# A change to a kernel

A Trainium2 kernel in raw Bass. Each change is traced through the code before it is run; then its result is given, and at the end why.

## The inputs

From the reference program:

~~~python
D_MODEL = 1024
BATCH = 1
SEQ = 256
DEPTH = 2
N_MIXERS = 2
SSM_EXPAND = 2
D_INNER = SSM_EXPAND * D_MODEL
HEAD_DIM = 64
N_SSM_HEADS = D_INNER // HEAD_DIM
N_GROUPS = 4
HEADS_PER_GROUP = N_SSM_HEADS // N_GROUPS
D_STATE = 128
SSM_CONV = 4
CONV_DIM = D_INNER + 2 * N_GROUPS * D_STATE
IN_PROJ_DIM = 2 * D_INNER + 2 * N_GROUPS * D_STATE + N_SSM_HEADS
CHUNK = 128
CF_KERNEL = 31
N_MEM = 256
XA_HEADS = 4
XA_HEAD_DIM = D_MODEL // XA_HEADS
D_FF = 2816
FFN_CONV = 3
EPS = 1e-6
_first_inputs = first_inputs
_narrow_inputs = first_inputs
PLE_DIM = 256
D_FF_2 = 4 * D_MODEL
NORM_EPS = 1e-6
ROPE_THETA = 500000.0
ROPE_FRACTION = 4
Q_BLOCK = 128
SB_HEADS = 8
SB_HEAD_DIM = 64
DIFF_HEADS = 4
DIFF_HEAD_DIM = 64
DIFF_V_DIM = 2 * DIFF_HEAD_DIM
SB_WIDTH = SB_HEADS * SB_HEAD_DIM
DIFF_QK_WIDTH = DIFF_HEADS * 2 * DIFF_HEAD_DIM
DIFF_V_WIDTH = DIFF_HEADS * DIFF_V_DIM
EVEN_IN_WIDTH = 3 * SB_WIDTH + 2 * DIFF_QK_WIDTH + DIFF_V_WIDTH
MOBA_HEADS = 16
MOBA_BLOCK = 256
def setup_inputs(seed=0):
    out = dict(first_inputs(seed))
    for name, value in second_inputs(seed + 1).items():
        if name != "x":
            out[name + "_2"] = value
    for name, value in third_inputs(seed + 2).items():
        if name != "x":
            out[name + "_3"] = value
    return out
def setup_inputs(seed=0):
    import zlib
    import numpy as np
    out = dict(_drawn_inputs(seed))
    spreads = {}
    factors = {'diff_lam_q1_2': 3.185,
     'diff_lam_k1_2': 2.752,
     'diff_lam_q2_2': 4.681,
     'diff_lam_k2_2': 3.238,
     'ple_norm_2': 2.827,
     'attn_norm_w_3': 4.043,
     'hg_lower_bound_3': 3.491,
     'hg_out_norm_w_3': 5.549,
     'mla_q_norm_w_3': 8.0,
     'mla_kv_norm_w_3': 8.0,
     'ffn_norm_w_3': 3.725,
     'router_group_b_3': 31.192,
     'router_expert_b_3': 8.0,
     'final_norm_w_3': 7.839}
    for name, (base, spread) in spreads.items():
        noise = np.random.default_rng([zlib.crc32(name.encode()), seed]).standard_normal(out[name].shape)
        drawn = base * np.exp(spread * noise) if base else spread * noise
        out[name] = __import__('jax').numpy.asarray(drawn.astype(out[name].dtype))
    for name, factor in factors.items():
        out[name] = (out[name] * factor).astype(out[name].dtype)
    return out
~~~

## The kernel

This version passes the check below. Parts that the changes do not touch are left out, as marked.

~~~python
import math
from contextlib import ExitStack
import numpy as np
import concourse.bass as bass
from concourse import mybir
F32 = mybir.dt.float32
I32 = mybir.dt.int32
ACT = mybir.ActivationFunctionType
ALU = mybir.AluOpType
AX = mybir.AxisListType
P = 128
T = 256
D = 1024
DC = D // P
# ... lines 15 to 25 left out
CF_K = 31
BIG = 1e30
BLOCKS_MOE = 4
BLOCK_SHARE = 0.50388
LINEARS = [
    ("ssm_x", 8, 12, 1), ("ssm_z", 8, 8, 1), ("ssm_out", 16, 4, 1),
    ("xa_k0", 8, 4, 1), ("xa_v0", 8, 4, 1), ("xa_q0", 8, 4, 1), ("xa_o0", 8, 4, 1),
    ("ffn_in0", 8, 22, 1), ("ffn_out0", 22, 4, 1),
    ("pw1", 8, 8, 1), ("pw2", 8, 4, 1),
    ("xa_k1", 8, 4, 1), ("xa_v1", 8, 4, 1), ("xa_q1", 8, 4, 1), ("xa_o1", 8, 4, 1),
# ... lines 36 to 44 stand in the diff
]
LIN = {name: (chunks, pairs, share) for name, chunks, pairs, share in LINEARS}
def whole(*names):
    return [(name, p) for name in names for p in range(LIN[name][1])]
SSM_X = (8, 9, 10, 11, 0, 1, 2, 3, 4, 5, 6, 7)
# ... lines 50 to 65 stand in the diff
MLP_SWEEP = 3
MLP_WHOLE = 4
def in_blocks(name, p):
    return name[:3] == "ff2" or (name[:3] == "ff1" and p >= MLP_WHOLE)
FFN_OUT_WHOLE = 3
def through_blocks(name, p):
    if name == "brb" or name == "bra" and p < 3:
        return True
    return name[:6] == "ffn_in" and p > 2 and p % 6 != 2 or name[:7] == "ffn_out" and p < FFN_OUT_WHOLE
_turns = [0] * NB
_bank = 0
_unit = 0
for _name, _p in ORDER:
# ... lines 79 to 101 left out
    ("dt_b", 32), ("A_log", 32), ("inv2", 1), ("inv3", 1),
]:
    VEC[_name] = _at
    _at += _n
NVEC = _at
CON = {"ident": 0, "ones": 128, "upto": 256, "from": 384, "cmask": 512, "iota": 896, "eps": 960, "order": 961, "late": 969, "share": 1033}
NCON = 1161
NORMS = [("mem", 8), ("ln", 8), ("qn", 3), ("kn", 2)]
NORM = {}
_at = 0
# ... lines 112 to 118 stand in the diff
    return unit_of(name, p, LIN[name][0] - 1) + 1
def bank_of(name, p):
    return BANK_AT[name, p]
class Own:
    def __init__(self, eng, sem):
        self.eng, self.sem, self.n = eng, sem, 0
    def __call__(self, ins):
        self.n += 1
        ins.then_inc(self.sem, 1)
    def wait(self):
# ... lines 129 to 147 left out
sq_pair sq_sum pre_stat pre_std xg_ready h_ready x_final
mem1_ready swept_conv swept_gate conv_mm conv_out
part_done second_in second_std hn_gate block_ready""".split()
def program(nc, io):
    with ExitStack() as ctx:
# ... lines 153 to 158 left out
        A = sb("arena", [P, ARENA, T])
# ... lines 160 to 168 left out
        sem = {n: ctx.enter_context(nc.semaphore(n)) for n in SEMS}
# ... lines 170 to 185 left out
        def tiles(base):
            return lambda t: A[:, base + t, :]
# ... lines 188 to 193 left out
        mix = tiles(MIX)
# ... lines 195 to 204 left out
        def half_pe(pe, name, p, m, src, tokens=False, ready=None):
            chunks, pairs, share = LIN[name]
            b, turn = bank_of(name, p), TURN_AT[name, p]
            if m == 0 and turn:
                pe.wait_ge(evac[b], turn)
            half = slice(m * P, m * P + P)
            for kc in range(chunks):
                u = unit_of(name, p, kc)
                if m == 0 and kc % 8 == 0 and p % share == 0:
                    pe.wait_ge(arrived[u % SLOTS], 16 * (u // SLOTS + 1))
                if ready and m == 0:
                    ready(pe, kc)
                w = W[:, u % SLOTS, kc % 8 if share == 1 else p % share * chunks + kc, :]
                l, r = (src(kc)[:, half], w) if tokens else (w[:, half], src(kc))
                mm = nc.tensor.matmul(PB[b][:, m * T:m * T + T], l, r, start=(kc == 0), stop=(kc == chunks - 1))
                if m == 1 and (kc % 8 == 7 or kc == chunks - 1):
                    mm.then_inc(sem["part_done"] if (name, p) in PART_AT else sem["unit_used"], 1)
        def linear_pe(pe, name, src, tokens=False, ready=None):
            for p in range(LIN[name][1]):
                for m in range(2):
                    half_pe(pe, name, p, m, src, tokens, ready if p == 0 else None)
# ... lines 226 to 238 left out
        PRE = {name: n for n, name in enumerate((
            "b1_0_in", "gate", "b1_0_mix", "xa_in0", "xa_out0", "ff_in0", "ff_out0", "b1_1_in", "b1_1_mix", "xa_in1", "xa_out1", "ff_in1",
            "ff_out1", "b2_0_in", "mlp0", "ple0", "b2_1_in", "mlp1", "ple1", "b3_in", "ffn3", "final3"))}
# ... lines 242 to 245 left out
        for name in PRE:
            SQ_AT[name] = _at
            _at += {"gate": 8, "b3_in": 12}.get(name, 4)
        DIRECT = ("xa_out1",)
# ... lines 250 to 254 left out
        def sums_pool(eng, own, name, base=SQ):
# ... lines 256 to 310 left out
        def copy_pair_act(act, name, p, dst, func=ACT.Identity):
            b = wait_pair(act, name, p)
            nc.scalar.activation(dst, bank(b), func).then_inc(evac[b], 1)
# ... lines 314 to 343 left out
        def copy_out_act(act, name, base, func=ACT.Identity, tokens=0):
            for p in range(LIN[name][1]):
                dst = token_pair(base, p, tokens) if tokens else A[:, base + 2 * p:base + 2 * p + 2, :]
                copy_pair_act(act, name, p, dst, func)
# ... lines 348 to 425 left out
        def weights_dve(dve, own, a0, comps, causal, lam=None):
# ... lines 427 to 451 left out
        def attend_dve(dve, own, heads, a0, b0, comps, causal, scale, lam=None):
# ... lines 453 to 458 left out
        def pv_causal(values, rows):
            def pv(h, pt, out):
                o = out[rows(h), 0:T]
# ... lines 462 to 500 left out
        def load_pool(pool, dst, src):
            pool.dma_start(dst, src).then_inc(sem["aux_in"], 16)
        def wait_load(eng, name):
            eng.wait_ge(sem["aux_in"], 16 * (LOADS.index(name) + 1))
# ... lines 505 to 624 left out
        def ssm_pe(pe):
# ... lines 626 to 638 left out
            wait_load(pe, "wdt")
# ... lines 640 to 644 left out
            for p in (10, 11):
                for m in range(2):
                    half_pe(pe, "ssm_x", p, m, ht)
# ... lines 648 to 654 left out
            for s in range(32):
                half_pe(pe, "ssm_x" if s < Z_AT else "ssm_z", s % Z_AT // 2, s % 2, ht)
# ... lines 657 to 670 left out
        def ssm_slot_act(act, s):
# ... lines 672 to 690 left out
            if s >= Z_AT and s % 2 and s < 32:
                copy_pair_act(act, "ssm_z", (s - Z_AT) // 2, A[:, Z + s - Z_AT - 1:Z + s - Z_AT + 1, :], ACT.Silu)
# ... lines 693 to 703 left out
        def ssm_act(act, own):
            act.dma_start(VT[:, 0:96], io["vec"][:, 0:96]).then_inc(sem["gains_in"], 16)
# ... lines 706 to 842 left out
        def rows_pool(pool, n):
            src = io["rows"][:, 4 * n:4 * n + 4, :].rearrange("c h t -> c (h t)").unsqueeze(0).broadcast_to([P, 2, 512])
            pool.dma_start(seg_rows(n), src).then_inc(sem[f"seg_in{n % 2}"], 16)
        def ssm_pool(pool, own):
            load_pool(pool, WDT, io["wdt"])
            sums_pool(pool, own, "b1_0_in")
            pool.wait_ge(sem["dte_ready"], 1)
            pool.dma_start(io["rows"].rearrange("c h t -> h c t"),
                           CS_ROWS.rearrange("h (c t) -> h c t", c=2)).then_inc(sem["aux_in"], 16)
            wait_load(pool, "rows")
            for n in range(2):
                rows_pool(pool, n)
            for g in range(4):
# ... lines 856 to 862 left out
                for half in range(2):
                    n = 2 * g + half
                    pool.wait_ge(sem["ecs_ready"], n + 1)
                    if n >= 2:
                        pool.wait_ge(sem["y_mm"], 2 * n - 2)
                    nc.gpsimd.tensor_tensor(flat(CEX + 2 * (half % 2), 2).rearrange("p (k t) -> p k t", k=4),
                                            flat(ECS, 2).rearrange("p (k t) -> p k t", k=4),
                                            A[:, XBC + 20 + g, P:T].unsqueeze(1).broadcast_to([P, 4, P]),
                                            ALU.mult).then_inc(sem["cp_ready"], 1)
                    if n + 2 < 8:
# ... lines 873 to 878 stand in the diff
                    own.wait()
                ins = nc.gpsimd.tensor_tensor(A[:, SQ2:SQ2 + 2, :], A[:, SQ2:SQ2 + 2, :],
                                              A[:, SQ2 + 2 * q:SQ2 + 2 * q + 2, :], ALU.add)
                if q < 7:
                    own(ins)
# ... lines 884 to 889 stand in the diff
        def memory_half_pe(pe, name, p, m):
            l = int(name[-1])
            if l:
                pe.wait_ge(sem["mem1_ready"], 1)
            half_pe(pe, name, p, m, tiles(MEMN[l]), name.startswith("xa_v"), normed_ready("mem") if name == "xa_k0" else None)
        def memory_pe(pe, name, p):
            for m in range(2):
                memory_half_pe(pe, name, p, m)
        def post_stats_pe(pe, name, p0, p1):
            if p0 == 0 and name in SUMS:
                pe.wait_ge(sem["sq_sum"], SUMS[name] + 1)
            for p in range(p0, p1):
                if p in (1, 2) and name in SUMS:
                    continue
                pe.wait_ge(sem["sq_pair"], SQ_AT[name] + p + 1)
                for t in (2 * p, 2 * p + 1):
                    mm = nc.tensor.matmul(STAT, ones, A[:, SQ + t, :], start=(t == 0), stop=(t == DC - 1))
# ... lines 907 to 918 stand in the diff
                    half_pe(pe, lin, p, m, src, ready=ready if p == 0 else None)
                    if p == 3 and m == 0:
                        post_stats_pe(pe, post, 0, 3)
            post_fill_pe(pe, post, 3)
        def post_act(act, name, lin, bias=None, first=0, stop=4):
            for p in range(first, stop):
                b = wait_pair(act, lin, p)
                if bias is None:
                    ins = nc.scalar.activation(A[:, SQ + 2 * p:SQ + 2 * p + 2, :], bank(b), ACT.Square)
# ... lines 928 to 942 left out
        def post_dve(dve, own, name, lin, norm, gain, factor=None):
# ... lines 944 to 949 left out
            for p in range(4):
# ... lines 951 to 954 left out
                nc.vector.tensor_tensor(x, x, m, ALU.add).then_inc(sem["x_final"], 1)
                dve.wait_ge(sem["x_final"], 4 * POST[name] + p + 1)
                gain_dve(dve, norm, p, gain)
        def x_after(name):
            return lambda eng, p: eng.wait_ge(sem["x_final"], 4 * POST[name] + p + 1)
        def g1(l, k):
            return lambda t: vec("norm_g", (6 * l + k) * 8 + t)
        def ssm_out_pe(pe):
            for p in range(4):
                for m in range(2):
                    half_pe(pe, "ssm_out", p, m, tiles(Z),
# ... lines 966 to 971 left out
                    if p == 1 and m == 0:
                        norm_pe(pe, "mem")
# ... lines 974 to 976 left out
        def ssm_out_act(act, own):
            act.wait_ge(sem["pre_stat"], PRE["gate"] + 1)
            nc.scalar.activation(SSMR, PB[6][:, 0:T], ACT.Sqrt, scale=1.0 / (2 * D), bias=eps).then_inc(sem["pre_std"], 1)
            wait_load(act, "mem")
            norm_act(act, "mem", tiles(MEM))
# ... lines 982 to 984 left out
        def ssm_out_dve(dve, own):
# ... lines 986 to 989 left out
            norm_dve(dve, own, "mem", tiles(MEM), lambda t: vec("mem_g", t), tiles(MEMN[0]))
# ... lines 991 to 1010 left out
        XA_PAIRS = {0: (("xa_q0", 0), ("xa_q0", 1), ("xa_v0", 0), ("xa_q0", 2), ("xa_v0", 1), ("xa_q0", 3), ("xa_v0", 2),
                        ("xa_v0", 3)),
                    1: (("xa_q1", 2), ("xa_v1", 3), ("xa_q1", 3))}
# ... lines 1014 to 1050 left out
        def xattn_pe(pe, l):
# ... lines 1052 to 1056 left out
            else:
                sweep_pe(pe, "xa_in1", [("xa_q1", 0), ("xa_q1", 1)], 4)
            n = 2 * len(XA_PAIRS[l])
            for s in range(n):
                name, p = XA_PAIRS[l][s // 2]
                if name.startswith("xa_v"):
                    memory_half_pe(pe, name, p, s % 2)
                else:
                    half_pe(pe, name, p, s % 2, ht, ready=h_after(f"xa_in{l}"))
                xattn_slot_pe(pe, l, s)
            for kc in range(8):
                pe.wait_ge(sem["o_evac"], XA_A0[l] + kc // 2 + 1)
                sweep_step_pe(pe, whole(f"xa_o{l}"), tiles(XO), kc)
                xattn_slot_pe(pe, l, n + kc)
            post_fill_pe(pe, f"xa_out{l}", 0)
        def memory_copy_act(act, name, p):
            l = int(name[-1])
            dst = token_pair(XV[l], p, D) if name.startswith("xa_v") else A[:, XK[l] + 2 * p:XK[l] + 2 * p + 2, :]
            copy_pair_act(act, name, p, dst)
        def xattn_act(act, own, l):
# ... lines 1077 to 1087 left out
            for s in range(n + 8):
                if s < n and s % 2:
# ... lines 1090 to 1092 left out
                    else:
                        copy_pair_act(act, name, p, A[:, XQ + 2 * p:XQ + 2 * p + 2, :])
                if s in XA_T[l]:
                    pts_act(act, XA_A0[l] + XA_T[l].index(s), PB[6], False)
                if s in XA_PV[l]:
                    h = XA_PV[l].index(s)
                    o_act(act, XA_A0[l] + h, flat(XO + 2 * h, 2), PB[7][:, :])
                if s in XA_S[l]:
                    exp_act(act, XA_A0[l] + XA_S[l].index(s), False)
            post_act(act, f"xa_out{l}", f"xa_o{l}")
# ... lines 1103 to 1108 stand in the diff
                for p in range(2):
                    scaled_dve(dve, "xa_q1", p, A[:, XQ + 2 * p:XQ + 2 * p + 2, :])
            for s in range(2 * len(XA_PAIRS[l]) + 8):
                if s - 1 in XA_S[l]:
                    weights_dve(dve, own, XA_A0[l] + XA_S[l].index(s - 1), 1, False)
                if s in XA_S[l]:
                    a = XA_A0[l] + XA_S[l].index(s)
                    smax_dve(dve, a, a, 1, False, 1.0 / 16)
            post_gain_dve(dve, f"xa_out{l}", f"xa_o{l}", g1(l, 3))
            post_dve(dve, own, f"xa_out{l}", f"xa_o{l}", f"ff_in{l}", g1(l, 4))
# ... lines 1119 to 1260 left out
        def ffn_pe(pe, l):
# ... lines 1262 to 1267 left out
            for p in range(2, 22):
# ... lines 1269 to 1273 left out
                else:
                    for m in range(2):
                        half_pe(pe, name, p, m, ht, ready=h_after(f"ff_in{l}") if p == 2 else None)
            for n in range(len(IN_PAIRS), len(FFN_UNITS)):
                ffn_block_pe(pe, l, n)
            for p in range(FFN_OUT_WHOLE, 4):
                for m in range(2):
                    half_pe(pe, out, p, m, tiles(FF))
# ... lines 1282 to 1284 left out
        def ffn_act(act, own, l):
# ... lines 1286 to 1312 left out
            if l:
                tables_act(act, 0)
            post_act(act, f"ff_out{l}", f"ffn_out{l}", stop=3)
            if l == 0:
                act.wait_ge(sem["unit_used"], units_done("ffn_out0", 2))
                for k in range(CF_K):
                    ins = nc.scalar.activation(diag(k), ident, ACT.Identity, scale=vec("dw_w", k * 8 + PE_TILE))
                ins.then_inc(sem["conv_base"], 1)
            post_act(act, f"ff_out{l}", f"ffn_out{l}", first=3)
# ... lines 1322 to 1327 stand in the diff
            if p < 2:
                wait_evac(dve, name, p)
            dve.wait_ge(sem["conv_base"], CB0[l] + p + 1)
            for s in range(1, 3):
                for j in range(2):
                    d = first(j)
                    ins = nc.vector.scalar_tensor_tensor(
                        out=d[:, s:T], in0=src[:, j, 0:T - s], scalar=vec("ffn_cw", (3 * l + 2 - s) * 44 + col + j),
                        in1=d[:, s:T], op0=ALU.mult, op1=ALU.add)
# ... lines 1337 to 1341 left out
        def ffn_dve(dve, own, l):
# ... lines 1343 to 1376 left out
            for m in range(3 * FFN_OUT_WHOLE):
# ... lines 1378 to 1389 left out
                if l == 1 and m == 3:
                    tables_dve(dve, own, "pos2", vec("inv2", 0))
# ... lines 1392 to 1399 left out
            else:
                post_dve(dve, own, "ff_out1", "ffn_out1", "b2_0_in", lambda t: vec("attn2", t))
        def ffn_pool(pool, own, l):
            sums_pool(pool, own, f"ff_in{l}")
            if l == 1:
                pool.wait_ge(sem["o_evac"], XA_A0[1] + 4)
                load_pool(pool, A[:, 40, :].bitcast(I32), io["pos2"])
# ... lines 1407 to 1413 left out
        cvt = tiles(CV)
# ... lines 1415 to 1424 left out
        def wait_glu(eng, q):
            if q == 0:
                eng.wait_ge(sem["swept_conv"], 5)
            else:
                wait_evac(eng, "pw1", 2 * q + 1)
        def conf_pe(pe):
            sweep_pe(pe, "b1_1_in", [("pw1", 0), ("pw1", 1)], 4)
            for p in range(2, 8):
                for m in range(2):
                    half_pe(pe, "pw1", p, m, ht, ready=h_after("b1_1_in") if p == 2 else None)
            memory_pe(pe, "xa_k1", 2)
            wait_glu(pe, 2)
            pe.wait_ge(sem["conv_base"], CB0[1])
            for k in range(CF_K):
                mm = nc.tensor.matmul(PB[6][:, k:T], diag(CF_K - 1 - k), A[:, CIN + PE_TILE, 0:T - k], start=(k == 0),
                                      stop=(k == CF_K - 1))
            mm.then_inc(sem["mean_mm"], 1)
# ... lines 1442 to 1447 stand in the diff
                    pe.wait_ge(sem["cv_ready"], 1 if t in DVE_TILES[0] else 2)
                else:
                    pe.wait_ge(sem["conv_out"], TAPS if t in POOL_TILES[0] else 2 * TAPS)
                mm = nc.tensor.matmul(PB[7][:, T:512], ones, cvt(t), start=(n == 0), stop=(n == 7))
# ... lines 1452 to 1457 stand in the diff
            for j in range(1 if q == PE_TILE // 2 else 2):
                ins = nc.scalar.activation(cvt(2 * q + j), conv_in(2 * q + j), ACT.Identity,
                                           bias=vec("dw_b", 2 * q + j), scale=vec("dw_w", (CF_K - 1) * 8 + 2 * q + j))
            ins.then_inc(sem["cv_base"], 1)
        def conf_act(act, own):
            squares_act(act, "b1_1_in", x_after("ff_out0"))
            std_act(act, "b1_1_in")
            for q in range(4):
                if q == 0:
                    wait_evac(act, "pw1", 0)
                    src = pw1_swept(0)
                else:
                    b = wait_pair(act, "pw1", 2 * q)
# ... lines 1471 to 1480 left out
                    conv_products_act(act, 10 * q - 10, 10 * q)
            conf_base_act(act, 3)
            conv_products_act(act, 30, 40)
            memory_copy_act(act, "xa_k1", 2)
            conv_products_act(act, 40, 43)
            act.wait_ge(sem["mean_mm"], 1)
            nc.scalar.activation(cvt(PE_TILE), PB[6][:, 0:T], ACT.Identity, bias=vec("dw_b", PE_TILE)).then_inc(sem["cv_base"], 1)
            conv_products_act(act, 43, 46)
            memory_copy_act(act, "xa_k1", 3)
# ... lines 1490 to 1500 stand in the diff
        def glu_dve(dve, q):
            if q == 0:
                dve.wait_ge(sem["swept_gate"], 1)
                wait_evac(dve, "pw1", 1)
                src = pw1_swept(1)
            else:
                wait_evac(dve, "pw1", 2 * q)
                b = wait_pair(dve, "pw1", 2 * q + 1)
                src = bank(b)
# ... lines 1510 to 1555 left out
        def conf_dve(dve, own):
            rstd_dve(dve, own, "b1_1_in")
            for p in range(2):
                scaled_dve(dve, "pw1", p, pw1_swept(p))
# ... lines 1560 to 1573 left out
            post_gain_dve(dve, "b1_1_mix", "pw2", g1(1, 1), lambda t: vec("pw2_b", t))
            post_dve(dve, own, "b1_1_mix", "pw2", "xa_in1", g1(1, 2))
# ... lines 1576 to 1602 left out
        def stick_scores_pe(j):
            for lo, hi, k0, q0 in ((0, T, 0, 0), (T, 384, P, P)):
                for e in range(2):
                    rows = slice(64 * e, 64 * e + 64)
                    mm = nc.tensor.matmul(PB[4 + e][:, lo:hi], A[rows, AK + j // 2, k0:k0 + P], A[rows, AQ + j // 2, q0:T],
# ... lines 1608 to 1674 left out
        def even_slot_pe(pe, s):
            v = flat(BV, 4).rearrange("p (m n) -> p m n", m=2)
            if s in DIFF_S[::2]:
# ... lines 1678 to 1684 left out
                for lo, hi, q, k in ((0, P, 0, P), (P, 384, P, T)):
                    for c in range(2):
                        rows = slice(64 * c, 64 * c + 64)
                        mm = nc.tensor.matmul(PB[4 + c][:, lo:hi], A[rows, BQ + h, q:q + P], A[rows, BK + h, 0:k], start=True,
# ... lines 1689 to 1739 left out
        def even_pe(pe):
            sweep_pe(pe, "b2_0_in", EVEN[0:2], 4)
            half_pe(pe, "ab_bv", 0, 0, ht, True, h_after("b2_0_in"))
            pe.wait_ge(sem["exp_out"], 1)
            pe.wait_ge(sem["pre_std"], PRE["b2_0_in"] + 1)
            half_pe(pe, "ab_bv", 0, 1, ht, True)
            for s in range(18):
                name, p, tokens = even_pair(3 + s // 2)
                half_pe(pe, name, p, s % 2, ht, tokens)
                even_slot_pe(pe, s)
            for i, kc in enumerate(OUT_ORDER):
# ... lines 1751 to 1754 left out
                sweep_step_pe(pe, whole("ab_out"), tiles(EO), kc, OUT_ORDER[0], OUT_ORDER[-1])
# ... lines 1756 to 1788 left out
        def even_copy_act(act, i):
            name, p, tokens = even_pair(i)
            base = EVEN_SRC[name]
            copy_pair_act(act, name, p, token_pair(base, p, 512) if tokens else A[:, base + 2 * p:base + 2 * p + 2, :])
        def even_act(act, own):
            squares_act(act, "b2_0_in", x_after("ff_out1"))
# ... lines 1795 to 1800 left out
            squares_act(act, "mlp0", lambda e, p: wait_evac(e, "ab_out", p))
# ... lines 1802 to 1828 left out
                own.wait()
                nc.vector.scalar_tensor_tensor(out=o, in0=o, scalar=SUBG, in1=v, op0=ALU.mult,
                                               op1=ALU.mult).then_inc(sem["hn_out"], 1)
        def even_dve(dve, own):
            rstd_dve(dve, own, "b2_0_in")
            scaled_dve(dve, "ab_bq", 0, even_rot[0][2])
            scaled_dve(dve, "ab_bk", 0, even_rot[1][2])
            own.wait()
            dve.wait_ge(sem["lam_ready"], 1)
# ... lines 1838 to 1844 stand in the diff
                add_pair_dve(dve, "ab_out", p)
                gain_dve(dve, "mlp0", p, lambda t: vec("mlp2", t))
        def even_pool(pool, own):
# ... lines 1848 to 1861 stand in the diff
        R0 = 4
        def add_pair_dve(dve, name, p):
            b = wait_pair(dve, name, p)
            x = X[:, 2 * p:2 * p + 2, :]
            nc.vector.tensor_tensor(x, x, bank(b), ALU.add).then_inc(evac[b], 1)
            wait_evac(dve, name, p)
        def moba_head(s):
            return 4 * (s // 6) + s % 6 if s % 6 < 4 and 0 <= s < 22 else None
        def moba_slot_pe(pe, s):
# ... lines 1871 to 1873 left out
            if h is not None and h % 2 == 0:
# ... lines 1875 to 1877 left out
                for lo, hi, q, k in ((0, P, 0, P), (P, 384, P, T)):
                    for e in range(2):
                        rows = slice(64 * e, 64 * e + 64)
                        mm = nc.tensor.matmul(PB[4 + e][:, lo:hi], A[rows, MQ + h // 2, q:q + P], A[rows, MK + h // 2, 0:k],
# ... lines 1882 to 1904 left out
        def moba_pe(pe):
            sweep_pe(pe, "b2_1_in", [("mb_q", 0), ("mb_k", 0)], 4)
            half_pe(pe, "mb_v", 0, 0, ht, True, h_after("b2_1_in"))
            half_pe(pe, "mb_v", 0, 1, ht, True)
            for s in range(18):
                name = ("mb_q", "mb_k", "mb_v")[s // 2 % 3]
                half_pe(pe, name, s // 6 + 1, s % 2, ht, name == "mb_v")
                moba_slot_pe(pe, s)
            for kc in range(8):
                pe.wait_ge(sem["o_evac"], B0["moba"] + 2 * kc + 2)
                sweep_step_pe(pe, whole("mb_out"), tiles(MO), kc)
                moba_slot_pe(pe, 18 + kc)
        def moba_copy_act(act, name, p):
            base = MOBA_SRC[name]
            copy_pair_act(act, name, p, token_pair(base, p, D) if name == "mb_v" else A[:, base + 2 * p:base + 2 * p + 2, :])
# ... lines 1920 to 1930 left out
        def moba_act(act, own):
# ... lines 1932 to 1937 left out
            squares_act(act, "mlp1", lambda e, p: wait_evac(e, "mb_out", p))
        def moba_dve(dve, own):
# ... lines 1940 to 1955 left out
            for p in range(4):
                add_pair_dve(dve, "mb_out", p)
                gain_dve(dve, "mlp1", p, lambda t: vec("mlp2", 8 + t))
        def moba_pool(pool, own):
# ... lines 1960 to 1962 left out
            load_pool(pool, flat(HM, 4)[:, 0:7 * P], io["levels"])
            load_pool(pool, A[:, 40, :].bitcast(I32), io["pos3"])
# ... lines 1965 to 2090 left out
        def mlp_pe(pe, l):
            sweep_pe(pe, f"mlp{l}", whole(f"ff1_{l}")[0:MLP_SWEEP], 4)
            for p in range(MLP_SWEEP, MLP_WHOLE):
                for m in range(2):
                    half_pe(pe, f"ff1_{l}", p, m, ht, ready=h_after(f"mlp{l}") if p == MLP_SWEEP else None)
            for k in range(BLOCKS):
                block_pe(pe, l, k)
        def mlp_act(act, own, l):
            std_act(act, f"mlp{l}")
            for p in range(16):
# ... lines 2101 to 2103 left out
                elif p < MLP_WHOLE:
                    copy_pair_act(act, f"ff1_{l}", p, f, ACT.Relu)
# ... lines 2106 to 2117 left out
        def mlp_dve(dve, own, l):
# ... lines 2119 to 2129 left out
            for k in range(BLOCKS):
# ... lines 2131 to 2138 left out
                if l == 1 and k == 18:
                    tables_dve(dve, own, "pos3", vec("inv3", 0))
                if l == 1 and k == 20:
                    bounds_dve(dve, own)
                if k < FF1_BLOCKS:
                    p = MLP_WHOLE + k
                    block_out_dve(dve, own, l, k, A[:, 2 * p:2 * p + 2, :])
                elif closes(k):
                    p = block_pair(k) - FF1_BLOCKS
                    x = X[:, 2 * p:2 * p + 2, :]
                    block_out_dve(dve, own, l, k, PAIR_OUT)
                    wait_block(dve, l, "out", block_pair(k))
                    nc.vector.tensor_tensor(x, x, PAIR_OUT, ALU.add).then_inc(sem["block_ready"], 1)
                    wait_block(dve, l, "x", p)
# ... lines 2153 to 2169 stand in the diff
                wait_evac(act, f"gate{l}", p)
                nc.scalar.activation(g, g, ACT.Sigmoid).then_inc(sem["swept_gate"], 1)
            for p in range(2, 4):
                copy_pair_act(act, f"gate{l}", p, A[:, 2 * p:2 * p + 2, :], ACT.Sigmoid)
            if l == 0:
                squares_act(act, "b2_1_in", lambda e, p: e.wait_ge(sem["x_final"], XF2 + p + 1))
            else:
                final2_squares_act(act)
        def ple_dve(dve, own, l):
            rstd_dve(dve, own, f"ple{l}")
            if l == 1:
                dve.wait_ge(sem["sincos"], 4)
            for p in range(2):
                scaled_dve(dve, f"gate{l}", p, A[:, 2 * p:2 * p + 2, :])
            for p in range(4):
                if p < 2:
                    dve.wait_ge(sem["swept_gate"], 2 * l + p + 2)
                else:
# ... lines 2188 to 2194 stand in the diff
                if l == 0:
                    gain_dve(dve, "b2_1_in", p, lambda t: vec("attn2", 8 + t))
                else:
                    gain_dve(dve, "b3_in", p, lambda t: G23[:, t:t + 1])
        def ple_pool(pool, own, l):
            sums_pool(pool, own, "b3_in" if l else "b2_1_in")
            if l:
                second_sums_pool(pool, own)
        HQ, HK, HB, HE, LAT, HM, HATT, QR, ROT3, QN, KN, MV = 0, 8, 16, 24, 32, 48, 53, 65, 72, 76, 84, 92
        HG, GA, GB = KN, MV, SM
# ... lines 2205 to 2209 left out
        lat_q, lat_kv = tiles(LAT), tiles(LAT + 3)
# ... lines 2211 to 2227 left out
        def final2_squares_act(act):
            squares_act(act, "b3_in", lambda e, p: e.wait_ge(sem["x_final"], XF2 + 4 + p + 1))
# ... lines 2230 to 2282 left out
        def mla_slot_pe(pe, s):
# ... lines 2284 to 2286 left out
            if h is not None:
# ... lines 2288 to 2293 left out
                rows = slice(64 * (h % 2), 64 * (h % 2) + 64)
                out = PB[4 + a % 2]
                for lo, hi, q, k in ((0, P, 0, P), (P, 384, P, T)):
                    nc.tensor.matmul(out[:, lo:hi], A[:, QN + h, q:q + P], A[:, KN + h, 0:k], start=True, stop=False)
                    mm = nc.tensor.matmul(out[:, lo:hi], A[rows, QR + h // 2, q:q + P], A[rows, LAT + 5, 0:k], start=False,
# ... lines 2299 to 2411 left out
        def block3_pe(pe):
            sweep_pe(pe, "b3_in", whole("hf"), 2, second_stats_pe)
            linear_pe(pe, "lat", ht, ready=h_after("b3_in"))
            for p in range(4):
                for m in range(2):
                    half_pe(pe, "hq", p, m, ht)
# ... lines 2418 to 2422 left out
            for name, p0 in (("uqn", 0), ("uqn", 2), ("uqr", 0), ("uk", 0), ("uk", 2), ("uv", 0), ("uv", 2)):
                q = name in ("uqn", "uqr")
                for p in (p0, p0 + 1):
                    for m in range(2):
                        half_pe(pe, name, p, m, lat_q if q else lat_kv, name == "uv",
# ... lines 2428 to 2430 left out
            for name, src, tokens in (("hi", ht, True), ("hg", ht, False), ("ga", ht, False), ("gb", ht, False)):
                for p in range(4):
                    for m in range(2):
                        half_pe(pe, name, p, m, src, tokens)
# ... lines 2435 to 2443 left out
            for m in range(2):
                half_pe(pe, "bra", 3, m, tiles(HQ))
            for p in range(4):
                for m in range(2):
                    half_pe(pe, "wout", p, m, tiles(GB),
# ... lines 2449 to 2456 left out
        def slot3_act(act, s):
            if s == 0:
                copy_pair_act(act, "uqn", 0, A[:, QN:QN + 2, :])
                copy_pair_act(act, "uqn", 1, A[:, QN + 2:QN + 4, :])
            if s == 1:
                copy_pair_act(act, "uqn", 2, A[:, QN + 4:QN + 6, :])
                copy_pair_act(act, "uqn", 3, A[:, QN + 6:QN + 8, :])
            if s == 2:
                copy_pair_act(act, "uqr", 0, A[:, QR:QR + 2, :])
                copy_pair_act(act, "uqr", 1, A[:, QR + 2:QR + 4, :])
            if s in (3, 4):
                for p in (2 * s - 6, 2 * s - 5):
                    copy_pair_act(act, "uk", p, A[:, KN + 2 * p:KN + 2 * p + 2, :])
            if s in (5, 6):
                for p in (2 * s - 10, 2 * s - 9):
                    copy_pair_act(act, "uv", p, token_pair(MV, p, D))
            if 7 <= s < SLOTS3 and s % 2 == 0:
                p = (s - 7) // 2 % 4
                if s < 15:
                    copy_pair_act(act, "hi", p, hvt[:, :, p * T:p * T + T])
                elif s < 23:
                    copy_pair_act(act, "hg", p, A[:, HG + 2 * p:HG + 2 * p + 2, :], ACT.Silu)
                elif s < 31:
                    copy_pair_act(act, "ga", p, A[:, GA + 2 * p:GA + 2 * p + 2, :], ACT.Sigmoid)
                elif s < 39:
                    copy_pair_act(act, "gb", p, A[:, GB + 2 * p:GB + 2 * p + 2, :], ACT.Sigmoid)
# ... lines 2483 to 2507 left out
        def block3_act(act, own):
# ... lines 2509 to 2515 left out
            copy_pair_act(act, "lat", 0, A[:, LAT:LAT + 2, :])
# ... lines 2517 to 2520 left out
            for p in range(1, 3):
                copy_pair_act(act, "lat", p, A[:, LAT + 2 * p:LAT + 2 * p + 2, :])
            norm_act(act, "qn", lat_q, lambda e, t: wait_evac(e, "lat", t // 2))
            copy_pair_act(act, "hq", 0, A[:, HQ:HQ + 2, :], ACT.Silu)
            norm_act(act, "kn", lat_kv, lambda e, t: wait_evac(e, "lat", (t + 3) // 2))
            for p in range(1, 4):
                copy_pair_act(act, "hq", p, A[:, HQ + 2 * p:HQ + 2 * p + 2, :], ACT.Silu)
# ... lines 2528 to 2690 left out
        def block3_pool(pool, own):
# ... lines 2692 to 2706 left out
            load_pool(pool, flat(33, 3)[:, 0:648], io["router"])
# ... lines 2708 to 2729 left out
        SLOTN = 64
# ... lines 2731 to 2747 left out
        def route_pair_pe(pe, p):
            pe.wait_ge(sem["xg_ready"], 4 * GAIN["ffn3"] + p + 1)
            if p == 0:
                wait_load(pe, "router")
# ... lines 2752 to 2962 left out
        hd = tiles(HD)
# ... lines 2964 to 3118 left out
        def down_pe(pe, i, j, last):
            wait_double(pe, MOE_DOUBLES * i + down_double(j), 0)
            for k in range(4):
# ... lines 3122 to 3124 left out
                for e in range(2):
                    tile = expert_unit(MOE_DOUBLES * i + down_double(j), e)
                    rows = slice(e * SLOTN, e * SLOTN + SLOTN)
                    mm = nc.tensor.matmul(PB[3 - j][rows, :], HIDT[:, k, rows], tile[:, k, :], start=(k == 0), stop=(k == 3))
                    if k == 3:
                        mm.then_inc(sem["unit_used"], 1)
        def compact_pair_pe(pe, i):
            last = i == PAIRS - 1
            pe.wait_ge(sem["xc_ready"], XC_STEP["pair", i])
            for half in range(2):
                for w in range(2):
                    wait_double(pe, MOE_DOUBLES * i + up_double(w, half), 0)
                    for k in range(4):
                        for e in range(2):
                            tile = expert_unit(MOE_DOUBLES * i + up_double(w, half), e)
                            rows = slice(e * SLOTN, e * SLOTN + SLOTN)
                            mm = nc.tensor.matmul(PB[w][rows, :], GATHERED[:, 4 * half + k, rows], tile[:, k, :],
# ... lines 3142 to 3267 left out
        def _(sp):
            def load(u, slot):
                dst = W[:, slot].rearrange("p a b -> p (a b)")
                sp.dma_start(dst, io["stream"][u]).then_inc(arrived[slot], 16)
            def load_first(q):
                sp.dma_start(W[:, 0, 2 * q:2 * q + 2].rearrange("p a b -> p (a b)"),
                             io["stream"][0][:, 2 * T * q:2 * T * q + 2 * T]).then_inc(piece_in[q] if q < 3 else arrived[0], 16)
            sp.dma_start(X[:, 0:2, :], io["x"][:, 0:2, :]).then_inc(sem["x_in"], 16)
            load_first(0)
            sp.dma_start(X[:, 2:4, :], io["x"][:, 2:4, :]).then_inc(piece_in[3], 16)
            load_first(1)
            sp.dma_start(X[:, 4:8, :], io["x"][:, 4:8, :]).then_inc(sem["x_rest"], 16)
# ... lines 3280 to 3282 left out
            sp.dma_start(CT[:, :], io["con"]).then_inc(sem["vec_in"], 16)
            sp.dma_start(VT[:, 96:NVEC], io["vec"][:, 96:NVEC]).then_inc(sem["vec_in"], 16)
            for s in range(2, SLOTS):
                load(s, s)
            with sp.Fori(0, DENSE_UNITS // SLOTS - 1) as i:
                for s in range(SLOTS):
                    sp.wait_ge(sem["unit_used"], SLOTS * i + s + 1)
                    dst = W[:, s].rearrange("p a b -> p (a b)")
                    sp.dma_start(dst, io["stream"][bass.ds(SLOTS * i + (SLOTS + s), 1)].rearrange("u p n -> (u p) n")
# ... lines 3292 to 3302 left out
            for b in range(HELD):
# ... lines 3304 to 3312 left out
                load_double(b, io["experts"][b])
            DOUBLES = PAIRS * MOE_DOUBLES
            with sp.Fori(0, DOUBLES // HELD - 1) as i:
                for b in range(HELD):
                    sp.wait_ge(sem["unit_used"], 2 * HELD * i + (DENSE_UNITS + 2 * b + 2))
                    load_double(b, io["experts"][bass.ds(HELD * i + (HELD + b), 1)].rearrange("u p n -> (u p) n"))
            for b in range(DOUBLES % HELD):
                n = DOUBLES // HELD * HELD + b
                sp.wait_ge(sem["unit_used"], DENSE_UNITS + 2 * (n - HELD) + 2)
                if n < DOUBLES - 1:
                    load_double(b, io["experts"][n])
                else:
                    for half, signal in enumerate((buffer_arrived(b)[0], free_slot(5)[0])):
                        sp.dma_start(BUFFERS[b][:, :, UNIT // 2 * half:UNIT // 2 * half + UNIT // 2],
                                     io["experts"][n].rearrange("p (e n) -> p e n", e=2)[:, :, UNIT // 2 * half:UNIT // 2 * half + UNIT // 2]
                                     ).then_inc(signal, 16)
            for b in range(4):
                sp.wait_ge(sem["out_ready"], b + 1)
                sp.dma_start(io["out"][:, 2 * b:2 * b + 2, :], XG[:, 2 * b:2 * b + 2, :]).then_inc(sem["out_written"], 16)
# ... lines 3332 to 3381 left out
def constants():
# ... lines 3383 to 3396 left out
    strict = np.zeros((P, 768), np.float32)
    q = np.arange(T)[None, :]
    strict[:, 0:T] = r < q
    strict[:, T:384] = r < k
    strict[:, 384:768] = (strict[:, 0:384] - 1) * BIG
    levels = np.concatenate([((r // (2 * m) == k // (2 * m)) & (r % (2 * m) < m) & (k % (2 * m) >= m))
# ... lines 3403 to 3410 left out
    return c, strict, levels, freq
# ... lines 3412 to 3415 left out
def stream(inp):
# ... lines 3417 to 3422 left out
    pw1 = inp["cf_pw1_w"][0]
# ... lines 3424 to 3426 left out
    mats = {
        "ssm_x": inp["ssm_in_w"][0][:, 2048:5120], "ssm_z": inp["ssm_in_w"][0][:, 0:2048], "ssm_out": inp["ssm_out_w"][0],
        "pw1": woven(pw1[:, D:], pw1[:, :D]), "pw2": inp["cf_pw2_w"][0],
        "ab_aq": ab[:, 0:512], "ab_ak": ab[:, 512:1024], "ab_av": ab[:, 1024:1536],
        "ab_bq": ab[:, 1536:2048], "ab_bk": ab[:, 2048:2560], "ab_bv": ab[:, 2560:3072], "ab_out": inp["ab_w_out_2"][0],
        "mb_q": mb[:, 0:D], "mb_k": mb[:, D:2 * D], "mb_v": mb[:, 2 * D:], "mb_out": inp["moba_w_out_2"][0],
# ... lines 3433 to 3439 left out
    for l in range(2):
# ... lines 3441 to 3445 left out
        mats[f"gate{l}"], mats[f"proj{l}"] = inp["ple_gate_2"][l], inp["ple_proj_2"][l]
# ... lines 3447 to 3469 left out
def kernel(**inputs):
# ... lines 3471 to 3473 left out
    con, strict, levels, freq = constants()
    rows = lambda a: np.broadcast_to(np.asarray(a).reshape(1, -1), (P, np.asarray(a).size))
# ... lines 3476 to 3478 left out
    vecs = [
# ... lines 3480 to 3487 left out
        rows(inp["ssm_dt_bias"]), rows(inp["ssm_A_log"]), freq,
    ]
    wdt = inp["ssm_in_w"][0][:, 5120:].reshape(8, P, 32).transpose(1, 0, 2)
    wr = np.concatenate([inp["router_group_w_3"][0], inp["router_expert_w_3"][0]], 1).reshape(8, P, 72).transpose(1, 0, 2)
    rb = np.concatenate([inp["router_group_b_3"][0], inp["router_expert_b_3"][0]])
    arrays = {
        "x": feature_major(inp["x"][0]), "mem": feature_major(inp["mem"][0]),
        "vec": np.concatenate(vecs, 1).astype(np.float32), "con": con, "strict": strict, "levels": levels,
        "wdt": wdt, "router": np.concatenate([wr.reshape(P, -1), rows(rb)], 1),
        "p": np.stack([feature_major(inp["p_2"][l, 0]) for l in range(2)]),
        "pos2": np.broadcast_to(inp["positions_2"].astype(np.int32), (P, T)),
        "pos3": np.broadcast_to(inp["positions_3"].astype(np.int32), (P, T)),
# ... lines 3500 to 3503 left out
    io = {}
    for k, v in arrays.items():
        io[k] = nc.dram_tensor(f"in_{k}", v.shape, mybir.dt.from_np(v.dtype), kind="ExternalInput").ap()
    io["rows"] = nc.dram_tensor("rows", (2, 32, P), F32, kind="Internal").ap()
    io["out"] = nc.dram_tensor("out_0", (P, DC, T), F32, kind="ExternalOutput").ap()
    program(nc, io)
# ... lines 3510 to 3512 left out
~~~

## The check

Each version is built for the chip and then run in the instruction-level simulator with its race detector on. The run must end, and the outputs must be finite and agree with the reference within bounds. A version can fail by a data race, a semaphore race, a deadlock, NaN or inf, wrong values, a read of memory that it has not written, or a refusal by the build. The simulator fills memory that was never written with NaN and refuses most reads of bytes that still belong to an earlier tile.

## Change 1, to the kernel above

~~~diff
--- before.py
+++ after.py
@@ -36,9 +36,9 @@
     ("ffn_in1", 8, 22, 1), ("ffn_out1", 22, 4, 1),
     ("ab_aq", 8, 2, 1), ("ab_ak", 8, 2, 1), ("ab_av", 8, 2, 1),
     ("ab_bq", 8, 2, 1), ("ab_bk", 8, 2, 1), ("ab_bv", 8, 2, 1), ("ab_out", 8, 4, 1),
-    ("ff1_0", 8, 16, 1), ("ff2_0", 32, 4, 1), ("gate0", 8, 4, 1), ("proj0", 2, 4, 4),
+    ("ff1_0", 8, 16, 1), ("ff2_0", 32, 4, 1), ("gate0", 8, 4, 1), ("proj0", 2, 4, 2),
     ("mb_q", 8, 4, 1), ("mb_k", 8, 4, 1), ("mb_v", 8, 4, 1), ("mb_out", 8, 4, 1),
-    ("ff1_1", 8, 16, 1), ("ff2_1", 32, 4, 1), ("gate1", 8, 4, 1), ("proj1", 2, 4, 4),
+    ("ff1_1", 8, 16, 1), ("ff2_1", 32, 4, 1), ("gate1", 8, 4, 1), ("proj1", 2, 4, 2),
     ("hq", 8, 4, 1), ("hf", 8, 4, 1), ("hi", 8, 4, 1), ("hg", 8, 4, 1), ("lat", 8, 3, 1),
     ("uqn", 3, 4, 2), ("uqr", 3, 2, 2), ("uk", 2, 4, 4), ("uv", 2, 4, 4),
     ("ga", 8, 4, 1), ("bra", 8, 4, 1), ("gb", 8, 4, 1), ("brb", 8, 4, 1), ("wout", 8, 4, 1),
@@ -50,16 +50,18 @@
 ORDER = [("ssm_x", _p) for _p in SSM_X] + whole("ssm_z", "ssm_out", "xa_k0")
 ORDER += [("xa_q0", 0), ("xa_q0", 1), ("xa_v0", 0), ("xa_q0", 2), ("xa_v0", 1), ("xa_q0", 3), ("xa_v0", 2), ("xa_v0", 3)]
 ORDER += whole("xa_o0") + [("xa_k1", 0)] + whole("ffn_in0", "ffn_out0") + [("xa_k1", 1)]
-ORDER += whole("pw1") + [("xa_k1", 2), ("xa_k1", 3), ("xa_v1", 0), ("xa_v1", 1)] + whole("pw2") + [("xa_v1", 2)]
-ORDER += [("xa_q1", 0), ("xa_q1", 1), ("xa_q1", 2), ("xa_v1", 3), ("xa_q1", 3)] + whole("xa_o1", "ffn_in1", "ffn_out1")
+ORDER += whole("pw1") + [("xa_k1", 2), ("xa_k1", 3), ("xa_v1", 0), ("proj0", 0), ("proj0", 1), ("xa_v1", 1), ("proj0", 2), ("proj0", 3)]
+ORDER += whole("pw2") + [("xa_v1", 2)]
+ORDER += [("xa_q1", 0), ("xa_q1", 1), ("xa_q1", 2), ("xa_v1", 3), ("xa_q1", 3)] + whole("xa_o1")
+ORDER += [("proj1", 0), ("proj1", 1)] + whole("ffn_in1", "ffn_out1") + [("proj1", 2), ("proj1", 3)]
 for _p in range(2):
     ORDER += [("ab_bq", _p), ("ab_bk", _p), ("ab_bv", _p)]
 for _p in range(2):
     ORDER += [("ab_aq", _p), ("ab_ak", _p), ("ab_av", _p)]
-ORDER += whole("ab_out", "ff1_0", "ff2_0", "proj0", "gate0")
+ORDER += whole("ab_out", "ff1_0", "ff2_0", "gate0")
 for _p in range(4):
     ORDER += [("mb_q", _p), ("mb_k", _p), ("mb_v", _p)]
-ORDER += whole("mb_out", "ff1_1", "ff2_1", "proj1", "gate1")
+ORDER += whole("mb_out", "ff1_1", "ff2_1", "gate1")
 ORDER += whole("hf", "lat", "hq", "uqn", "uqr", "uk", "uv", "hi", "hg", "ga", "gb", "brb", "bra", "wout")
 NARROW = ("ssm_x", "ssm_z", "lat", "hq", "uqn", "uqr", "uk", "uv", "hi", "hg", "ga", "gb", "brb", "bra")
 UNIT_AT, BANK_AT, TURN_AT, PART_AT = {}, {}, {}, {}
@@ -112,7 +114,7 @@
 for _i, (_name, _n) in enumerate(NORMS):
     NORM[_name] = (_i, _n, _at)
     _at += _n
-LOADS = ["wdt", "rows", "mem", "pos2", "strict", "p0", "p1", "levels", "pos3", "router"]
+LOADS = ["wdt", "rows", "mem", "p0", "p1", "pos2", "strict", "levels", "pos3", "router"]
 def unit_of(name, p, kc):
     return UNIT_AT[name, p - p % LIN[name][2]] + kc // 8
 def units_done(name, p):
@@ -873,6 +875,8 @@
                         rows_pool(pool, n + 2)
             pool.wait_ge(sem["y_mm"], 16)
             load_pool(pool, A[:, MEM:MEM + 8, :], io["mem"])
+            for l in range(2):
+                load_pool(pool, A[:, PIN[l]:PIN[l] + 2, :], io["p"][l])
             for q in range(1, 8):
                 pool.wait_ge(sem["sq_pair"], SQ_AT["gate"] + q + 1)
                 if q > 1:
@@ -884,6 +888,14 @@
             ins.then_inc(sem["sq_sum"], 1)
             sums_pool(pool, own, "b1_0_mix")
             sums_pool(pool, own, "xa_in0")
+        PIN, PROJ = (112, 114), (100, 108)
+        PROJ_FILL = {"xa_out1": 0, "ff_out1": 2}
+        def proj_pe(pe, l, p):
+            wait_load(pe, f"p{l}")
+            for m in range(2):
+                half_pe(pe, f"proj{l}", p, m, tiles(PIN[l]))
+        def proj_copy_act(act, l, p):
+            copy_pair_act(act, f"proj{l}", p, A[:, PROJ[l] + 2 * p:PROJ[l] + 2 * p + 2, :])
         POST = {"b1_0_mix": 0, "xa_out0": 1, "ff_out0": 2, "b1_1_mix": 3, "xa_out1": 4, "ff_out1": 5}
         MEM, MEMN, SWEPT = 40, {0: 56, 1: 64}, 30
         FILL = {"b1_0_mix": ("xa_k0", 0), "xa_out0": ("xa_k1", 0), "ff_out0": ("xa_k1", 1), "b1_1_mix": ("xa_v1", 2)}
@@ -907,12 +919,14 @@
             if p1 == 4:
                 mm.then_inc(sem["pre_stat"], 1)
         def post_fill_pe(pe, name, p0):
-            fill = FILL.get(name)
-            if fill:
-                memory_half_pe(pe, *fill, 0)
+            def fill_pe(half):
+                if name in FILL:
+                    memory_half_pe(pe, *FILL[name], half)
+                if name in PROJ_FILL:
+                    proj_pe(pe, 1, PROJ_FILL[name] + half)
+            fill_pe(0)
             post_stats_pe(pe, name, p0, 4)
-            if fill:
-                memory_half_pe(pe, *fill, 1)
+            fill_pe(1)
         def out_pe(pe, post, lin, src, ready):
             for p in range(4):
                 for m in range(2):
@@ -1103,6 +1117,9 @@
             std_act(act, f"xa_out{l}")
             if l == 0:
                 memory_copy_act(act, *FILL["xa_out0"])
+            else:
+                for p in range(2):
+                    proj_copy_act(act, 1, p)
         def xattn_dve(dve, own, l):
             rstd_dve(dve, own, f"xa_in{l}")
             if l:
@@ -1322,6 +1339,9 @@
             std_act(act, f"ff_out{l}")
             if l == 0:
                 memory_copy_act(act, *FILL["ff_out0"])
+            else:
+                for p in range(2, 4):
+                    proj_copy_act(act, 1, p)
         def ffn_taps_dve(dve, own, l, p):
             name, q, first = f"ffn_in{l}", p // 2, branch(UV if p % 2 else UG, p // 2)
             src, col = conv_source(name, p), (22 if p % 2 else 0) + 2 * q
@@ -1442,6 +1462,8 @@
             memory_pe(pe, "xa_k1", 3)
             memory_pe(pe, "xa_v1", 0)
             for n, t in enumerate((5, 2, 3, 0, 1, 6, 7, 4)):
+                if n in (5, 7):
+                    proj_pe(pe, 0, n // 7)
                 if t == PE_TILE:
                     pe.wait_ge(sem["cv_base"], 5)
                 elif t in TAP_BANK:
@@ -1452,6 +1474,8 @@
             mm.then_inc(sem["mean_mm"], 1)
             memory_pe(pe, "xa_v1", 1)
             norm_pe(pe, "ln")
+            for p in range(2, 4):
+                proj_pe(pe, 0, p)
             out_pe(pe, "b1_1_mix", "pw2", cvt, lambda e, kc: e.wait_ge(sem["ln_out"], kc + 1))
         def conf_base_act(act, q):
             wait_glu(act, q)
@@ -1490,11 +1514,15 @@
             conv_products_act(act, 46, 52)
             memory_copy_act(act, "xa_v1", 0)
             conv_products_act(act, 52, 60)
+            for p in range(2):
+                proj_copy_act(act, 0, p)
             norm_act(act, "ln", cvt, lambda e, t: e.wait_ge(sem["centered"], t // 4 + 1))
             memory_copy_act(act, "xa_v1", 1)
             for t in range(8):
                 act.wait_ge(sem["normed"], NORM["ln"][2] + t + 1)
                 nc.scalar.activation(cvt(t), cvt(t), ACT.Silu, bias=vec("ln_b", t)).then_inc(sem["ln_out"], 1)
+            for p in range(2, 4):
+                proj_copy_act(act, 0, p)
             post_act(act, "b1_1_mix", "pw2", lambda t: vec("pw2_b", t))
             std_act(act, "b1_1_mix")
             memory_copy_act(act, *FILL["b1_1_mix"])
@@ -1838,7 +1866,7 @@
             dve.wait_ge(sem["sincos"], 2)
             for r in range(2):
                 rot_dve(dve, own, r, *even_rot[r])
-            wait_load(dve, "p1")
+            wait_load(dve, "strict")
             for s in range(26):
                 even_slot_dve(dve, own, s)
             for p in range(4):
@@ -1848,14 +1876,10 @@
             pool.wait_ge(sem["sincos"], 2)
             load_pool(pool, flat(48, 3), io["strict"])
             sums_pool(pool, own, "b2_0_in")
-            pool.wait_ge(sem["x_final"], XF2)
-            for l in range(2):
-                load_pool(pool, A[:, PIN + 2 * l:PIN + 2 * l + 2, :], io["p"][l])
             for r, (name, p, pair) in enumerate(even_rot):
                 rot_pool(pool, own, r, name, p, pair)
             sums_pool(pool, own, "mlp0")
         MQ, MK, MVT, MO = 0, 8, 16, 24
-        PIN = 84
         MOBA_SRC = {"mb_q": MQ, "mb_k": MK, "mb_v": MVT}
         moba_rot = [(("mb_q", "mb_k")[r % 2], r // 2, (pair_tiles(MQ, 4), pair_tiles(MK, 4))[r % 2][r // 2])
                     for r in range(8)]
@@ -2153,17 +2177,14 @@
                     gain_dve(dve, f"ple{l}", p, lambda t: vec("ple2", 8 * l + t))
         def mlp_pool(pool, own, l):
             sums_pool(pool, own, f"ple{l}")
-        PROJ, GT = 32, 40
+        GT = 40
         XF2 = 4 * len(POST)
         def ple_pe(pe, l):
-            wait_load(pe, "p1")
-            linear_pe(pe, f"proj{l}", tiles(PIN + 2 * l))
             sweep_pe(pe, f"ple{l}", whole(f"gate{l}")[0:2], 2)
             for p in range(2, 4):
                 for m in range(2):
                     half_pe(pe, f"gate{l}", p, m, ht, ready=h_after(f"ple{l}") if p == 2 else None)
         def ple_act(act, own, l):
-            copy_out_act(act, f"proj{l}", PROJ)
             std_act(act, f"ple{l}")
             for p in range(2):
                 g = A[:, 2 * p:2 * p + 2, :]
@@ -2188,7 +2209,7 @@
                     wait_evac(dve, f"gate{l}", p)
                 wait_evac(dve, f"proj{l}", p)
                 x, t = X[:, 2 * p:2 * p + 2, :], A[:, GT + 2 * (p % 2):GT + 2 + 2 * (p % 2), :]
-                own(nc.vector.tensor_tensor(t, A[:, 2 * p:2 * p + 2, :], A[:, PROJ + 2 * p:PROJ + 2 * p + 2, :], ALU.mult))
+                own(nc.vector.tensor_tensor(t, A[:, 2 * p:2 * p + 2, :], A[:, PROJ[l] + 2 * p:PROJ[l] + 2 * p + 2, :], ALU.mult))
                 own.wait()
                 nc.vector.tensor_tensor(x, x, t, ALU.add).then_inc(sem["x_final"], 1)
                 dve.wait_ge(sem["x_final"], XF2 + 4 * l + p + 1)
~~~

### Trace

1. The hunks in diff order.
- LINEARS: proj0 and proj1 go from share 4 to share 2, so each matrix takes two weight units.
- ORDER: the proj0 pairs move among the late xa_v1 pairs before pw2. The proj1 pairs move to either side of ffn_in1/ffn_out1. The old places before gate0 and gate1 are removed.
- LOADS: p0 and p1 move to places 3 and 4, and pos2 and strict to 5 and 6; this resets the thresholds on `aux_in`.
- ssm_pool: two loads into arena tiles 112..115 follow the mem load.
- New PIN = (112, 114), PROJ = (100, 108), PROJ_FILL, `proj_pe`, `proj_copy_act`.
- `post_fill_pe`: each half may run a proj1 pair.
- xattn_act and ffn_act (l = 1) and conf_act: copies out of PSUM into PROJ.
- conf_pe: proj0 pairs at n = 5, n = 7 and after norm_pe.
- even_dve waits for strict instead of p1; even_pool loses the `x_final` wait and the p loads; the old PIN goes.
- ple_pe and ple_act lose the projection; ple_dve reads `PROJ[l]`.

2. Does the PE issue order match ORDER? In conf_pe, xa_v1 0 runs, then `n in (5, 7)` gives `n // 7` = 0 and 1, then xa_v1 1, then proj0 2 and 3, then pw2. ORDER lists the same. For xa_out1, `PROJ_FILL[name] + half` gives 0 and 1, between xa_o1 and ffn_in1. For ff_out1 it gives 2 and 3, provided that the left-out end of ffn_pe calls post_fill_pe for l = 1. The printed part agrees.

3. Do the weight indices hold at share 2? `p % share * chunks + kc` runs over 0, 1 for an even p and 2, 3 for an odd p, inside the 8 places of a unit. `p % share == 0` waits for arrival at p = 0 and p = 2, once per unit. `unit_of` uses `p - p % 2`, so pairs 0,1 and 2,3 stay together in ORDER. The unit total grows by two (one more per matrix). The table building and the end of the load loop are left out; the printed loop uses DENSE_UNITS by name.

4. Could conf deadlock between PE and ACT? ACT copies proj0 0 and 1 after product 60 and before the ln norm. PE issues both before the final mean matmul, and their issue depends on cv_ready, conv_out and cv_base = 5, all fed by work ahead of that ACT point as far as is printed. proj0 2 and 3 are issued before pw2 and copied after the eight Silu activations. pw2 itself needs those `ln_out` counts. No cycle appears, though the bank numbers are left out, so each bank wait cannot be evaluated.

5. PROJ[1] covers 108..115 and so overlaps PIN 112..115. Is an input overwritten while live? Copy p = 2 writes 112..113, which is PIN[0], last read by proj0 3 much earlier on PE. Copy p = 3 writes 114..115 after `wait_pair` on proj1 3. PE matmuls complete in program order, so proj1 2 and 3 have both read PIN[1] by then. The overlap is safe.

6. Does anything else use tiles 100..115 from the ssm tail to ple1? ARENA, SQ, SQ2, Z, FF, CV and the others are left out, so this cannot be closed. The printed block-2 and ple bases (0..47, 48..50) stay clear.

7. Are the new `aux_in` thresholds right in count? The pool order is wdt, rows, mem, p0, p1, then pos2, strict, levels, pos3, router. That equals LOADS. wdt = 16, rows = 32, mem = 48, p0 = 64, p1 = 80, pos2 = 96, strict = 112. The counts are consistent.

8. Is each threshold met only by its own DMA? `load_pool` does `.then_inc(sem["aux_in"], 16)` on one shared semaphore. Before mem, pool executes `wait_load(pool, "rows")`, so the value is 32 with nothing outstanding there. Then come mem and, at once, `for l in range(2): load_pool(pool, A[:, PIN[l]:PIN[l] + 2, :], io["p"][l])`. No wait stands between the three. Mem is 128 × 8 × 256 × 4 bytes = 1 MiB; each p load is 256 KiB.

9. The reader is `wait_load(act, "mem")` in ssm_out_act, still 48, that is 32 + 16. Each DMA contributes 16 increments from engines that finish independently. The Trainium skill's page on DMA states that two DMAs in flight sharing one semaphore can let a threshold pass before the earlier one has fully landed, because early completions of the later one fill the count. Fourteen from mem with two from p0 reach 48 while part of mem has not landed, and `norm_act(act, "mem", tiles(MEM))` then reads it. Being issued on one queue does not order them.

10. Does another wait close this? In the printed lines ACT reaches `norm_act` through pre_stat and mem only; pre_stat for the gate depends on squares, not on p1. The same flaw sits in `wait_load(pe, "p0")` = 64, which p1 can help meet; it runs much later, but no wait for 80 precedes it in conf_pe.

11. Did the code before avoid this? It loaded strict, p0 and p1 together, yet even_dve waited for `"p1"`, the last of the group, where all 16 × 3 are needed. Mem was then alone in flight until its reader passed, since the next load waited for later work (for l = 1, `o_evac`). The change breaks that property for mem and p0. For strict it holds: `pool.wait_ge(sem["sincos"], 2)` precedes it, and it is the latest load when even_dve waits.

12. Removed waits: the old `x_final` wait guarded the old 84..87 and goes with those loads. ple_dve keeps `wait_evac(dve, f"proj{l}", p)` before reading `PROJ[l]`, so the new copies are ordered with the read.

13. Weighing. The overlap, order and counts close on printed lines; arena tenants and banks stay unseen. The fault met first is the wait at 48 on `aux_in`, which increments of mem, p0 and p1 can all meet. It lies in the issue structure and holds on every schedule for a detector of semaphore races. The forecast is a semaphore race at the mem wait, reached in the ssm output stage.

Verdict before the run: it fails with a semaphore race (chance of passing: 10 in 100).

### Result

The version failed with a semaphore race.

~~~text
SemaphoreRace: Activation (I-13027) waits for semaphore $105 aux_in >= 48, which can be met by Pool (I-20021) (incremented it to 48) and also by Pool (I-20023) (incremented it to 80): on hardware the wait may pass after either.
~~~

## Trying a fix

Steps 8 and 9 found this fault. On `aux_in`, I-20021 is the mem load (to 48) and I-20023 the p1 load (to 80). The p0 wait at 64, with p1 next, has the same slip. Each load has to follow the landing of the one before.

~~~diff
--- before.py
+++ after.py
@@ -877,4 +877,5 @@
             load_pool(pool, A[:, MEM:MEM + 8, :], io["mem"])
             for l in range(2):
+                wait_load(pool, ("mem", "p0")[l])
                 load_pool(pool, A[:, PIN[l]:PIN[l] + 2, :], io["p"][l])
             for q in range(1, 8):
@@ -1424,4 +1425,5 @@
             if l == 1:
                 pool.wait_ge(sem["o_evac"], XA_A0[1] + 4)
+                wait_load(pool, "p1")
                 load_pool(pool, A[:, 40, :].bitcast(I32), io["pos2"])
             for q in range(11):
~~~

Pool issues p0 only after 48, p1 only after 64 and pos2 only after 80, so an uncounted increment is always ordered after the counted ones. The new waits depend on DMAs already issued and add no cycle. The remaining risk is a second fault hidden behind the first: other tenants of tiles 100 to 115 in left-out lines, or an ordering that the removed `x_final` wait once gave. Chance of passing: 66 in 100.

The patched version passed the check.

The run confirms that the race at 48 is gone and no other fault appears; the patched version was not run on a chip. The patch cures the fault by ordering each p load, and pos2, behind the landing before it. It gives up the overlap of the three transfers, and Pool waits for 48 and 64 ahead of the gate additions. Issuing the p loads after that loop, with the same waits, was another place. The try's sentence that each load has to follow the landing of the one before is stricter than the rule: a load that is ordered after the reader's wait is safe too. The wait before pos2 was not tested alone.

## Why change 1 failed

A wait for at least a count on a semaphore raised by DMAs is safe only if every increment that it does not count is ordered after the wait, or after the increments that it does count. The message names a wait that breaks this, and the Trainium skill's DMA page gives the mechanism. That page reports stale reads on trn2, so a run on a chip could go wrong too: `norm_act` may read part of MEM before it lands. Before the change, the next load after mem was pos2, held behind `o_evac`.

The trace in hindsight. The forecast was right. Steps 8 and 9 decided it. One false detail, in step 11: the old code "loaded strict, p0 and p1 together". In the printed old `even_pool`, `sums_pool(pool, own, "b2_0_in")` and `pool.wait_ge(sem["x_final"], XF2)` stood between strict and the p loads; only p0 and p1 were issued back to back.

Step 10's second fault, the wait at 64 that p1 could help meet, was never reported by a run. The trace did not name the pair of p1 and pos2: in the failing version Pool had no printed wait for 80 of its own before the pos2 load, but `proj_pe` waits for 80 ahead of the `pre_stat` of `xa_out1`, and Pool's `sums_pool` for `ff_in1` comes behind that, so pos2 was already ordered after that wait. The patched version has a wait at both places.

Steps 2, 3, 4 and 6 rested partly on left-out lines. The failing result did not settle their doubts; the pass of the patched version, which keeps ORDER, the shares and the tiles of the change, shows no fault there under the check.

To carry over. When a load is moved or added on a semaphore shared by several DMAs, check that no later load on it can be issued before every earlier one has landed or its readers have passed their thresholds, or that the reader waits for the whole group.
